# A change to a kernel

A Trainium2 kernel in raw Bass. Each change is traced through the code before it is run; then its result is given, and at the end why.

## The inputs

From the reference program:

~~~python
D_MODEL = 1024
BATCH = 1
SEQ = 512
DEPTH = 1
D_MIX = D_MODEL
SB_HEADS = 8
SB_HEAD_DIM = 64
SB_WIDTH = SB_HEADS * SB_HEAD_DIM
RW_HEADS = 8
RW_HEAD_DIM = 64
RW_WIDTH = RW_HEADS * RW_HEAD_DIM
LORA_W = 64
LORA_A = 64
LORA_G = 128
RW_IN = 3 * RW_WIDTH + LORA_W + LORA_A + LORA_G
SB_IN = 3 * SB_WIDTH
N_IN = SB_IN + RW_IN
Q_BLOCK = 128
N_GROUPS = 4
EXPERTS_PER_GROUP = 8
N_EXPERTS = N_GROUPS * EXPERTS_PER_GROUP
TOP_K_IN_GROUP = 2
D_EXPERT = 256
RMS_EPS = 1e-6
GN_EPS = 64e-5
HEAD_DIM = 64
A_Q_HEADS = 8
A_KV_HEADS = 2
A_WINDOW = 128
B_GROUPS = ((128, 1), (512, 4), (2048, 16))
B_HEADS_PER_GROUP = 8
A_WIDTH = A_Q_HEADS * HEAD_DIM
B_WIDTH = B_HEADS_PER_GROUP * HEAD_DIM
N_BRANCHES = 2
N_BUCKETS = 32
MAX_DISTANCE = 1024
REL_HEADS = A_Q_HEADS + len(B_GROUPS) * B_HEADS_PER_GROUP
IN_WIDTH = sum(PROJ_SIZES)
EPS = 1e-6
NEG_INF = -1e30
_drawn_inputs = setup_inputs
def setup_inputs(seed=0):
    out = dict(first_inputs(seed))
    for name, value in second_inputs(seed + 1).items():
        if name != "x":
            out[name + "_2"] = value
    return out
def setup_inputs(seed=0):
    import zlib
    import numpy as np
    out = dict(_drawn_inputs(seed))
    spreads = {}
    factors = {'sb_out_g': 3.172,
     'rw_w2': 4.104,
     'rw_a0': 3.041,
     'rw_k_k': 3.72,
     'rw_k_a': 4.116,
     'rw_ln_w': 3.579,
     'rw_ln_b': 4.055,
     'router_grp_b': 6.473,
     'router_exp_b': 5.078,
     'final_norm_g': 2.838,
     'norm_gain_2': 8.0,
     'q_norm_a_2': 8.0,
     'k_norm_a_2': 8.0,
     'q_norm_b_2': 8.0,
     'k_norm_b_2': 8.0,
     'sink_a_2': 8.0,
     'b_merge_2': 8.0}
    for name, (base, spread) in spreads.items():
        noise = np.random.default_rng([zlib.crc32(name.encode()), seed]).standard_normal(out[name].shape)
        drawn = base * np.exp(spread * noise) if base else spread * noise
        out[name] = jnp.asarray(drawn.astype(out[name].dtype))
    for name, factor in factors.items():
        out[name] = (out[name] * factor).astype(out[name].dtype)
    return out
~~~

## The kernel

This version passes the check below. Parts that the changes do not touch are left out, as marked.

~~~python
from contextlib import ExitStack
import numpy as np
import concourse.bass as bass
from concourse import mybir
F32 = mybir.dt.float32
F32R = mybir.dt.float32r
I32 = mybir.dt.int32
ALU = mybir.AluOpType
ACT = mybir.ActivationFunctionType
AX_X = mybir.AxisListType.X
P = 128
S = 512
# ... lines 13 to 15 left out
NH = 8
HD = 64
HW = NH * HD
FT = HW // P
SB_IN = 3 * HW
RW_IN = 3 * HW + 64 + 64 + 128
RT = RW_IN // P
# ... lines 23 to 25 left out
NEG = -1e30
LOG_BITS = 30
CH = 64
# ... lines 29 to 34 left out
CAP = 64
NB = 6
FRESH = 3
GB, YB = 3, 3
LAG = 6
FC = DE // P
# ... lines 41 to 49 left out
class Scope:
# ... lines 51 to 61 left out
    def sb(self, name, shape, dt=F32):
        return self.stack.enter_context(self.nc.sbuf_tensor(name, shape, dt))
# ... lines 64 to 67 left out
    def sem(self, name):
        self.own.append(self.nc.alloc_semaphore(name))
        return self.own[-1]
    def sems(self, name, n):
        return [self.sem(f"{name}{i}") for i in range(n)]
# ... lines 73 to 76 left out
def make_masks(pool, made, const):
    n = [0]
    def step(ins):
        n[0] += 1
        ins.then_inc(made, 1)
        pool.wait_ge(made, n[0])
    cm = const["causal"]
    step(pool.memset(cm[:, :, :], 1.0))
# ... lines 85 to 98 stand in the diff
        step(pool.memset(lv, 0.0))
        v = lv.rearrange("p (b h x) -> p b h x", h=2, x=m)[:, :, 0, :]
        step(pool.memset(v, 1.0))
        nb = P // (2 * m)
        step(pool.affine_select(out=v, in_=v, fill=0.0, base=-m, pattern=[[-2 * m, nb], [0, m]],
                                compare_op=ALU.is_ge, channel_multiplier=1))
        step(pool.affine_select(out=v, in_=v, fill=0.0, base=2 * m, pattern=[[2 * m, nb], [0, m]],
                                compare_op=ALU.is_gt, channel_multiplier=-1))
    for b in (0, CH):
        step(pool.tensor_copy(const["level"][b:b + CH, :, :], wide[b:b + CH, :, b:b + CH]))
        step(pool.tensor_copy(const["chunk_causal"][b:b + CH, :, :], cm[b:b + CH, :, b:b + CH]))
        step(pool.tensor_copy(const["eye"][b:b + CH, :], const["ident"][b:b + CH, b:b + CH]))
class Setup:
    def __init__(self, s, A, const, bank):
        self.A, self.const, self.bank = A, const, bank
# ... lines 114 to 116 left out
    def load(self, sp, first, last):
# ... lines 118 to 128 left out
    def make(self, pool):
        const, ident = self.const, self.const["ident"]
        n = [0]
        def step(ins):
            n[0] += 1
            ins.then_inc(self.made, 1)
            pool.wait_ge(self.made, n[0])
        step(pool.memset(ident[:, :], 0.0))
        step(pool.affine_select(out=ident[:, :], in_=ident[:, :], compare_op=ALU.not_equal, fill=1.0, base=0,
                                pattern=[[-1, P]], channel_multiplier=1))
# ... lines 139 to 146 left out
    def turn(self, pe):
        pe.wait_ge(self.made, 2)
        pe.wait_ge(self.loaded, 16 * len(PARAM_ROWS))
        pe.transpose(self.bank[:, 0:P], self.rows[:, :], self.const["ident"][:, :]).then_inc(self.turned, 1)
    def pad(self, dve):
        dve.memset(self.rows[:, :], 0.0).then_inc(self.padded, 1)
    def copy(self, dve):
        const, par = self.const, self.const["par"]
# ... lines 155 to 158 left out
        dve.tensor_scalar(const["one_minus_mu"][:, :], par[:, mu:mu + RT], -1.0, 1.0, ALU.mult, ALU.add).then_inc(self.copied, 1)
        ka = PARAM_AT["rw_k_a"]
        dve.tensor_scalar(const["one_minus_ka"][:, :], par[:, ka:ka + FT], -1.0, 1.0, ALU.mult, ALU.add).then_inc(self.copied, 1)
        dve.wait_ge(self.copied, 3)
class Features:
    def __init__(self, s, tag, src, scale, gain, dst, const, banks, diag):
        self.src, self.scale, self.gain, self.dst, self.const, self.banks = src, scale, gain, dst, const, banks
# ... lines 166 to 168 left out
    def scales(self, dve):
        for c in range(TT):
            dve.tensor_scalar(self.diag[:, c, :], self.const["ident"][:, :], self.scale[:, c:c + 1], None, ALU.mult).then_inc(self.diag_ready, 1)
# ... lines 172 to 182 left out
    def high(self, act, k):
        act.wait_ge(self.turned, k + 1)
        act.activation(self.dst[0][:, k, :], self.banks[k % len(self.banks)][:, :], ACT.Copy, scale=self.gain_col(k)).then_inc(self.high_st, 1)
    def low(self, dve, k):
        dve.wait_ge(self.high_st, k + 1)
        dve.scalar_tensor_tensor(out=self.dst[1][:, k, :], in0=self.banks[k % len(self.banks)][:, :], scalar=self.gain_col(k),
                                 in1=self.dst[0][:, k, :], op0=ALU.mult, op1=ALU.subtract).then_inc(self.low_st, 1)
UNIT = 256
def first_weights(s, A, raw):
    w = A["w_in"].rearrange("l (k p) n -> p (l k) n", p=P)
    cols = [SB_IN + UNIT * i for i in range(RW_IN // UNIT)] + [UNIT * i for i in range(SB_IN // UNIT)]
    return SplitWeights(s, "w_in", w, cols, UNIT, raw=raw).place_parts(s)
class EarlyFeatures:
    def __init__(self, s, A, const, um, tmp, banks, H, made):
        self.made = made
        self.A, self.const, self.um, self.tmp, self.banks, self.H = A, const, um, tmp, banks, H
# ... lines 199 to 201 left out
        self.loaded, self.started, self.lora, self.squared, self.summed, self.bounded = (
            s.sem("early_" + n) for n in ("lora_loaded", "chunk_starts", "lora_inputs", "kk_squared", "kk_summed", "kk_bounded"))
# ... lines 204 to 214 left out
    def lora_inputs(self, act, mixed):
        act.preload_act_table_set("sigmoid_and_others")
        act.wait_ge(mixed, RT)
        act.activation(self.um[0:64, 3 * FT, :], self.um[0:64, 3 * FT, :], ACT.Tanh).then_inc(self.lora, 1)
        act.activation(self.um[:, 3 * FT + 1, :], self.um[:, 3 * FT + 1, :], ACT.Sigmoid).then_inc(self.lora, 1)
    def squares(self, act, f):
        if f >= 2:
            act.wait_ge(self.summed, f - 1)
# ... lines 223 to 259 left out
    def step(self, dve, ins):
        self.n += 1
        ins.then_inc(self.dv, 1)
        dve.wait_ge(self.dv, self.n)
# ... lines 264 to 275 left out
        self.step(dve, dve.scalar_tensor_tensor(out=cum3, in0=ends, scalar=-0.5, in1=cum3, op0=ALU.mult, op1=ALU.add))
# ... lines 277 to 323 left out
        const["wide_level"] = s.sb("wide_level", [P, LEVELS, P])
# ... lines 325 to 342 left out
            def _(sp):
                sp.wait_ge(setup.padded, 1)
                setup.load(sp, 0, 8)
                wts.load(sp, 0)
                setup.load(sp, 8, len(PARAM_ROWS))
                wts.load(sp, 1)
                for i in range(2, NU):
                    wts.load(sp, i)
                    if i == 3:
                        early.load(sp)
# ... lines 353 to 400 left out
            def _(pool):
                setup.make(pool)
                make_masks(pool, masks_made, const)
                early.make_starts(pool)
# ... lines 405 to 496 left out
    for _ in range(n):
# ... lines 498 to 503 left out
class SplitWeights:
    def __init__(self, s, tag, w, cols, unit, used=None, raw=None, first=None, first_in=None):
        self.w, self.cols, self.unit, self.used = w, cols, unit, used
# ... lines 507 to 510 left out
        self.first, self.first_in = first, first_in
        self.loaded = s.sems(tag + "_loaded", 2)
        self.high, self.low = s.sem(tag + "_high_ready"), s.sem(tag + "_low_ready")
    def place_parts(self, s):
        both = [s.sb(f"{self.tag}_{n}", [P, 2, KC, self.unit], F32R) for n in ("high", "low")]
# ... lines 516 to 519 left out
    def load(self, sp, n):
        if n >= 2:
            sp.wait_ge(self.low, n - 1)
        sp.dma_start(self.slot(n), self.w[:, :, self.cols[n]:self.cols[n] + self.unit]).then_inc(self.loaded[n % 2], 16)
    def split_high(self, act, n):
# ... lines 525 to 530 left out
        else:
            act.wait_ge(self.loaded[n % 2], 16 * (n // 2 + (1 if n % 2 or self.first is None else 0)))
        act.activation(self.part[0][n % 2], self.slot(n), ACT.Copy).then_inc(self.high, 1)
    def split_low(self, dve, n):
# ... lines 535 to 538 left out
        dve.wait_ge(self.high, n + 1)
        dve.tensor_tensor(self.part[1][n % 2], self.slot(n), self.part[0][n % 2],
                          ALU.subtract).then_inc(self.low, 1)
# ... lines 542 to 545 left out
    def first_low(self, dve, k, high, made):
        dve.wait_ge(high, k + 1)
        dve.tensor_tensor(self.part[1][0][:, k, :], self.raw[0][:, k, :], self.part[0][0][:, k, :], ALU.subtract).then_inc(made, 1)
    def wait(self, pe, n):
        pe.wait_ge(self.low, n + 1)
    def parts(self, n, k, cols):
        return [p[n % 2][:, k, cols] for p in self.part]
def par_col(const, i):
    return const["par"][:, i:i + 1]
def stick_breaking(nc, const, qk, v, raw, um, R, H):
    OFF = [0, 512, 1024, 896]
    N = 1280
    COLS = (slice(2 * S, N), slice(S, 2 * S), slice(0, S))
    with Scope(nc) as s:
# ... lines 560 to 619 stand in the diff
                        pe.wait_ge(raw_ready, f - 1)
                    else:
                        pe.wait_ge(bonus_st, FT)
                    if f == FT - 1:
                        pe.wait_ge(norm.logged, 1)
                    for i in blocks:
                        for b in range(2):
                            m = pe.matmul(avt[f % 2][b * HD:(b + 1) * HD, i * P:S], v[:, i, (2 * f + b) * HD:(2 * f + b + 1) * HD],
                                          blk(wt[:, (2 * f + b) % 4, :], i), start=(i == 0), stop=(i == TT - 1))
# ... lines 629 to 635 left out
                for h in range(NH):
                    suffix(h)
                    if h >= 2:
                        values(h // 2 - 1, (0,) if h % 2 == 0 else (1, 2, 3))
                    if h + 2 < NH:
                        scores(h + 2)
                    if h == NH - 2:
                        pe.wait_ge(raw_ready, 2)
                        norm.sum(pe, 0, avt[1][:, :])
                        pe.wait_ge(w_ready, 3 * (NH - 1))
                        norm.sum(pe, 1, zt[0][:, 0:S])
                values(FT - 1, (0,))
                values(FT - 1, (1, 2, 3))
            @block.vector
            def _(dve):
                def softplus(h):
# ... lines 652 to 699 stand in the diff
                def weights(h):
# ... lines 701 to 707 stand in the diff
                for h in range(NH):
                    if h + 1 < NH:
                        log_rest(h + 1)
# ... lines 711 to 719 left out
                    if h == NH - 2:
                        norm.log(act, 0, avt[1][:, :])
                        norm.log(act, 1, zt[0][:, 0:S])
                        norm.inverse(act, 0)
                        norm.inverse(act, 1)
                act.wait_ge(av_ready, NH)
                act.activation(raw[:, FT - 1, :], avt[(FT - 1) % 2][:, :], ACT.Copy).then_inc(raw_ready, 1)
class HeadNorm:
    def __init__(self, s, const, x, tiles):
        self.const, self.x, self.first = const, x, tiles[0]
        self.sq, self.rs = s.sb(f"sbn_sq{tiles[0]}", [P, len(tiles), S]), s.sb(f"sbn_rstd{tiles[0]}", [P, len(tiles), S])
        self.squared, self.summed, self.logged, self.rstd, self.scaled = (
            s.sem(f"heads{tiles[0]}_{n}") for n in ("squares", "sums", "logs", "rstd", "scaled"))
    def square(self, act, f):
        act.activation(self.sq[:, f - self.first, :], self.x[:, f, :], ACT.Square).then_inc(self.squared, 1)
    def sum(self, pe, f, out):
        i = f - self.first
        pe.wait_ge(self.squared, i + 1)
        pe.matmul(out, self.const["heads"][:, :], self.sq[:, i, :], start=True, stop=True).then_inc(self.summed, 1)
    def log(self, act, f, sums):
        i = f - self.first
        act.wait_ge(self.summed, i + 1)
# ... lines 742 to 751 left out
def rwkv_chunks(nc, A, const, um, R, scratch, heads):
    G = 2 * TT
    vT = um[:, 2 * FT:3 * FT, :]
    with Scope(nc) as s:
        tok = s.sb("token_side", [P, 2, TT, 5, P])
        KK, BV, V, B, K = range(5)
        sc = s.sb("chunk_scores", [P, 2, G, 4, CH])
# ... lines 759 to 770 left out
        u_ready, u_st = s.sems("u_ready", 2), s.sems("u_stored", 2)
        xu_ready, ux_ready = s.sems("xu_ready", 2), s.sems("ux_ready", 2)
        x_st, xt_st = s.sems("x_stored", 2), s.sems("xt_stored", 2)
# ... lines 774 to 778 left out
        ident, eye = const["ident"][:, :], const["eye"]
# ... lines 780 to 794 left out
        with nc.Block() as block:
            @block.sync
            def _(sp):
                sp.dma_start(R["g2"], A["rw_g2"][0]).then_inc(g2_in, 16)
                sp.wait_ge(g2_in, 16)
            @block.tensor
            def _(pe):
                def scores(f):
# ... lines 803 to 806 left out
                    for r in range(2):
                        if f % 2:
                            pe.wait_ge(sc_st, 4 * (f - 1) + 2 * r + 2)
                        for p in (2 * r, 2 * r + 1):
                            for j, src in enumerate((R["bh"], R["kh"])):
                                for h, hs in halves:
                                    for odd in range(2):
                                        at = (p % 2) * 4 * CH + j * 2 * CH
# ... lines 815 to 883 left out
                def outputs(f):
# ... lines 885 to 887 left out
                    for g in range(G):
                        p, at = g // 2, (g // 2) * 2 * CH
# ... lines 890 to 895 left out
                def states(f):
# ... lines 897 to 900 left out
                    for g in range(G):
                        p, at = g // 2, (g // 2) * 2 * HD
# ... lines 903 to 932 left out
            def _(pool):
                for p in range(2):
                    pool.memset(u[p], 0.0).then_inc(zeroed, 1)
                for n in range(2, LEVELS * (FT // 2)):
                    old, new = (n - 2) % LEVELS, n % LEVELS
                    for q in range(2):
                        pool.wait_ge(ux_ready[q], n - 1)
                        if old == 0:
                            pool.wait_ge(x_st[q], (LEVELS - 1) * (n // LEVELS) + 1)
                    pool.memset(stale(u[new % 2], old, new), 0.0).then_inc(zeroed, 1)
            @block.scalar
            def _(act):
# ... lines 945 to 968 left out
                def store_states(f):
                    for h, hs in halves:
                        act.wait_ge(m_st, 2 * f + h + 1)
                        for p in range(TT):
                            c, at = 2 * p + h, p * 2 * HD + HD
# ... lines 974 to 997 left out
            def _(dve):
                def mask_scores(f):
                    mask = const["chunk_causal"][:, :, :].rearrange("p k t -> p (k t)").unsqueeze(1).to_broadcast([P, 2, 4 * CH])
# ... lines 1001 to 1087 left out
            def _(sp):
                for n in range(2):
                    next_w.load(sp, n)
# ... lines 1091 to 1133 left out
                        dve.scalar_tensor_tensor(out=state(c + 1, f), in0=z_bank[f][:, 0:HD], scalar=R["step"][:, f, c:c + 1],
                                                 in1=mn[:, f, c, 1, :], op0=ALU.mult, op1=ALU.add).then_inc(zs, 1)
# ... lines 1136 to 1163 left out
            def _(act):
                act.preload_act_table_set("natural_log_exp_and_others")
                for f in range(FT):
                    act.wait_ge(gate_ready, f + 1)
                    act.activation(R["gate"][:, f, :], g_bank[f % 2][:, :], ACT.Copy).then_inc(gate_st, 1)
                for i in range(FT):
                    act.wait_ge(cent, i + 1)
                    if i >= 2:
                        act.wait_ge(var, i - 1)
                    act.activation(sq[:, i % 2, :], xc[:, i % 2, :], ACT.Square).then_inc(sqd, 1)
                    act.wait_ge(var, i + 1)
                    if i >= 2:
                        act.wait_ge(fin, 3 * (i - 2) + 1)
                    act.activation(rs[:, i % 2, :], v_bank[i % 2][:, :], ACT.Ln, scale=1.0 / HD, bias=const["gn_eps"][:, :]).then_inc(lg, 1)
                    act.wait_ge(lg, i + 1)
                    act.activation(rs[:, i % 2, :], rs[:, i % 2, :], ACT.Exp, scale=-0.5).then_inc(rstd, 1)
def out_projection(nc, const, wts, xT, h, tag, out=None, early=None):
    NU = len(wts.cols)
    with Scope(nc) as s:
        if early is None:
            wts.place_parts(s)
            x_parts = [s.sb(f"{tag}_x_{n}", [P, KC, S], F32R) for n in ("high", "low")]
# ... lines 1186 to 1194 left out
        with nc.Block() as block:
            @block.sync
            def _(sp):
# ... lines 1198 to 1221 left out
                if out is not None:
                    for u in range(NU):
                        cols = slice(u * UNIT, (u + 1) * UNIT)
# ... lines 1225 to 1261 left out
            def _(act):
                for k in range(KC):
                    act.activation(x[0][k], xT[:, k, :], ACT.Copy).then_inc(x_high, 1)
                    wts.first_high(act, k, w_high)
                act.sem_inc(wts.high)
                wts.split_high(act, 1)
                if head:
                    act.preload_act_table(ACT.Sqrt)
                for u in range(NU):
                    wts.split_high(act, u + 2)
                    if head:
                        for k in (2 * u, 2 * u + 1):
                            head.store(act, k)
                        head.square(act, u, added)
                if head:
                    head.scale(act)
            @block.gpsimd
            def _(pool):
                if head:
                    head.constants(pool)
                    pool.wait_ge(x_low, KC)
                    head.lists.first_gather(pool)
            @block.vector
            def _(dve):
                for k in range(KC):
                    dve.wait_ge(x_high, k + 1)
                    dve.tensor_tensor(x[1][k], xT[:, k, :], x[0][k], ALU.subtract).then_inc(x_low, 1)
                    wts.first_low(dve, k, w_high, w_low)
                dve.wait_ge(w_low, KC)
                dve.sem_inc(wts.low)
                for u in range(NU):
                    wts.split_low(dve, u + 1)
                    for c in range(TT):
                        dve.wait_ge(ready, TT * u + c + 1)
                        dst = h[:, c, u * UNIT:(u + 1) * UNIT]
                        dve.tensor_tensor(dst, banks[(TT * u + c) % nb][:, 0:UNIT], dst, ALU.add).then_inc(added, 1)
                if head:
                    head.finish(dve)
                    head.choose(dve)
# ... lines 1301 to 1303 left out
        self.A, self.M, self.const, self.h = A, M, const, h
# ... lines 1305 to 1310 left out
        self.lt, self.at = self.hT[0:NL, 0, :], self.hT[:, 1, :].rearrange("p (j n) -> p j n", j=2 * TT)
# ... lines 1312 to 1324 left out
        self.both = s.sb("expert_both", [P, TT, NE])
# ... lines 1326 to 1362 left out
    def score(self, pe, k):
        if k == 0:
            pe.wait_ge(self.loaded, 64)
        pe.wait_ge(self.stored, k + 1)
        pe.matmul(self.l_bank[0:NL, :], self.w[:, k, :], self.hT[:, k % 2, :], start=(k == 0), stop=(k == KC - 1)).then_inc(self.scored, 1)
# ... lines 1368 to 1395 left out
        both = self.both[:, :, :].rearrange("p c e -> p (c e)")
# ... lines 1397 to 1424 left out
        def step(ins):
            n[0] += 1
            ins.then_inc(self.dv, 1)
            dve.wait_ge(self.dv, n[0])
# ... lines 1429 to 1442 left out
        step(dve.scalar_tensor_tensor(out=sel[:, :, :], in0=hot[0][:, :, :], scalar=NEG, in1=sel[:, :, :], op0=ALU.mult, op1=ALU.add))
# ... lines 1444 to 1517 left out
        at = s.sb("at_place", [P, 2 * TT, CAP])
# ... lines 1519 to 1552 left out
            def _(sp):
                last = rounds(sp)
                with sp.Fori(0, last) as rnd:
                    for e in range(NE - NB + 1):
                        if e < NE - NB:
                            sp.wait_ge(gu, rnd * NE + e + 1)
                            load_matrix(sp, A, M, "gate", e % NB, e + NB)
                            load_matrix(sp, A, M, "up", e % NB, e + NB)
                        if e:
                            sp.wait_ge(y_r, rnd * NE + e)
                            load_matrix(sp, A, M, "down", (e - 1) % NB, e - 1 + NB)
                    sp.wait_ge(y_r, rnd * NE + NE)
                    sp.sem_inc(seen_sp)
                    with sp.If(rnd + 1 < last):
                        for j in range(NB):
                            load_expert(sp, A, M, j, j)
                sp.dma_start(M["second_w"], second_columns(A)[0][:, :, second_columns(A)[1][0]:second_columns(A)[1][0] + UNIT]).then_inc(const["second_w_in"], 16)
                sp.dma_start(fin_g, A["final_norm_g"].rearrange("(a d) -> a d", a=1).broadcast_to([P, D])).then_inc(gain_in, 16)
                sp.wait_ge(places_free, last + 1)
                for c in range(TT):
                    sp.dma_start(yg[c], rows[:, c, :, :]).then_inc(got[c], 16)
# ... lines 1574 to 1759 left out
COL = {"qa": 0, "ka": 512, "va": 640, "qb": 768, "kb": 2304, "vb": 3840, "ga": 5376, "gb": 5888, "mg": 6400}
class BiasRows:
    def __init__(self, s, A, const, room, bank):
        self.A, self.const, self.bank = A, const, bank
# ... lines 1764 to 1796 left out
    cols = list(range(dilated, COL["ga"], UNIT)) + list(range(0, local, UNIT)) + list(range(local, dilated, UNIT))
    return A["w_in_2"].rearrange("l (k p) n -> p (l k) n", p=P), cols
def second_weights(s, A, const, first):
    w, cols = second_columns(A)
# ... lines 1801 to 1808 left out
def project_second(nc, A, const, hT, T, wts):
# ... lines 1810 to 1835 left out
    with Scope(nc) as s:
        sq, rs = (T["scratch"][:, i * 2 * S:(i + 1) * 2 * S].rearrange("p (b t) -> p b t", b=2) for i in range(2))
        sq_part = [s.sb(f"qk_sq_{n}", [P, b, S], F32R) for n, b in (("high", 2), ("low", 1))]
        bank = [s.ps(f"proj_ps{i}") for i in range(NBANK)]
        sums = [s.ps(f"qk_sum_ps{i}") for i in range(2)]
# ... lines 1841 to 1847 left out
        squared, summed, logged, rstd, gained, qk_st = (s.sem("head_norm_" + n) for n in ("squared", "summed", "logged", "rstd", "gained", "stored"))
        with nc.Block() as block:
            @block.sync
            def _(sp):
                rows = T["v_dram"].rearrange("(c p) w -> p c w", p=P)
                early = 2 * HW // UNIT
                bias.load(sp)
                for u in range(1, len(wts.cols)):
                    wts.load(sp, u)
                    if u == 2:
                        bias.store(sp)
                    if 3 <= u < early + 3:
                        cols = slice((u - 3) * UNIT, (u - 2) * UNIT)
                        sp.wait_ge(v_st, plain.index(last_job[u - 3]) + 1)
                        sp.dma_start(rows[:, :, cols], T["v12"][:, :, cols]).then_inc(T["v12_written"], 16)
                    if u == early + 4:
                        sp.wait_ge(T["v12_written"], 16 * early)
                        sp.wait_ge(bias.stored, 64)
                        load_bias(sp, const, T["band0"], 0, 0, 3 * P, T["band0_in"])
                sp.wait_ge(v_st, len(plain))
                for half in range(2):
                    to, frm = slice(half * CH, (half + 1) * CH), slice((1 - half) * CH, (2 - half) * CH)
                    sp.dma_start(T["v0"][to, 0, :], T["v0_plain"][to, half * (TT - 1), :]).then_inc(T["v0_in"], 16)
                    sp.dma_start(T["v0"][to, 1:TT, :], T["v0_plain"][frm, half:half + TT - 1, :]).then_inc(T["v0_in"], 16)
            @block.tensor
            def _(pe):
# ... lines 1874 to 1895 left out
                for n, (u, kind, x, dst, gain, perm) in enumerate(jobs):
# ... lines 1897 to 1912 left out
                    else:
                        cols, nc_ = (slice(P, 2 * P), TT) if kind == "va" else (slice(0, UNIT), 2)
# ... lines 1915 to 1954 left out
            def _(pool):
                for i in range(len(normed)):
                    pool.wait_ge(sq_high, i + 1)
                    if i:
                        pool.wait_ge(summed, i)
                    pool.tensor_tensor(sq_part[1][:, 0, :], sq[:, i % 2, :], sq_part[0][:, i % 2, :], ALU.subtract).then_inc(sq_low, 1)
            @block.vector
            def _(dve):
# ... lines 1963 to 1970 left out
                for m, (u, *_) in enumerate(jobs):
# ... lines 1972 to 1983 left out
                    if kind == "ka":
                        for head in range(2):
                            at = slice(head * HD, (head + 1) * HD)
# ... lines 1987 to 1993 left out
def windowed_attention(nc, const, T, next_w):
    HU = 4
    units = [(g, i, q) for g in range(3) for i in range(TT) for q in range(2)]
    NU = len(units)
    W = 3 * P
    with Scope(nc) as s:
        sc = s.sb("scores", [P, 2, HU, W])
# ... lines 2001 to 2026 left out
        def blocks(g, i):
# ... lines 2028 to 2033 left out
        def part(g, i, q, h, what):
            if g == 0:
                return (nm, dn)[what][:, 2 * i + q, h:h + 1]
            dst, at = (T["y0"], T["y12"])[g - 1], HW + what * NH + HU * q + h
            return dst[:, i, at:at + 1]
        with nc.Block() as block:
            @block.sync
            def _(sp):
                load_bias(sp, const, T["band1"], 1, CH, 2 * P, tiled[0])
                for k in range(2):
                    load_bias(sp, const, T["classes"][:, :, k * P:(k + 1) * P], 2 + k, 0, P, tiled[1 + k])
                sp.wait_ge(biased, HU * units.index((1, 0, 0)))
                sp.dma_start(T["v12"][:, :, :], T["v_dram"].rearrange("(t c) w -> t c w", c=CLS)).then_inc(v12_in, 16)
                sp.wait_ge(used, HU * units.index((2, 0, 0)))
                next_w.load(sp, 0)
                for c in range(CLS):
                    sp.wait_ge(o_st, units.index((2, c, 1)) + 1)
                    sp.dma_start(T["part_dram"].rearrange("(t c) w -> c t w", c=CLS)[c], T["y12"][:, c, :]).then_inc(class_out, 16)
                sp.wait_ge(class_out, 16 * CLS)
            @block.vector
            def _(dve):
                def step(ins):
                    n_small[0] += 1
                    ins.then_inc(small, 1)
                    dve.wait_ge(small, n_small[0])
                def bias(u, h):
# ... lines 2060 to 2071 left out
                    elif g == 1:
                        at = lo - (i * P - CH)
                        tile = T["band1"][:, head, at:at + w]
                    else:
                        at = lo - (i - 1) * P
# ... lines 2077 to 2116 left out
            def _(pe):
                def scores(n):
# ... lines 2119 to 2126 left out
                    for k in range(2 if g == 2 else 1):
                        for odd in range(2):
                            at = slice(odd * HD, (odd + 1) * HD)
# ... lines 2130 to 2183 left out
            def _(act):
                act.preload_act_table_set("natural_log_exp_and_others")
                for u in range(NU):
                    g, i, q = units[u]
                    w = width(u)
                    for h in range(HU):
                        act.wait_ge(biased, HU * u + h + 1)
                        act.activation(sc[:, u % 2, h, 0:w], sc[:, u % 2, h, 0:w], ACT.Exp, scale=-1.0, bias=part(g, i, q, h, 0),
                                       accum_out=part(g, i, q, h, 1)).then_inc(p_ready, 1)
                    if 2 <= u < 2 + TT:
                        act.activation(const["h"][:, u - 2, :], const["h"][:, u - 2, :], ACT.Copy, scale=const["fin_rstd"][:, u - 2:u - 1])
                    if g == 0:
                        act.wait_ge(less, u + 1)
                        act.activation(ex[:, u, :], ex[:, u, :], ACT.Exp).then_inc(sunk, 1)
# ... lines 2198 to 2214 left out
        def step(ins):
            n[0] += 1
            ins.then_inc(self.st, 1)
            dve.wait_ge(self.st, n[0])
# ... lines 2219 to 2240 left out
def gate_weights(s, A, raw):
    first = COL["ga"] // UNIT
# ... lines 2243 to 2247 left out
def gate_and_merge(nc, A, const, hT, T, merged, wts, next_w):
# ... lines 2249 to 2252 left out
    with Scope(nc) as s:
# ... lines 2254 to 2279 left out
        bank = [s.ps(f"gate_ps{i}") for i in range(NBANK)]
# ... lines 2281 to 2287 left out
        with nc.Block() as block:
            @block.sync
            def _(sp):
                for n in range(NU):
                    if n:
                        wts.load(sp, n)
                    if n == 0:
                        groups.load(sp)
                    if n == NU - 2:
                        sp.wait_ge(turned, 2 * FT)
                        next_w.load(sp, 0)
                    if n < 2:
                        sp.dma_start(bw[n][:, :, :], (wa, wb)[n]).then_inc(b_in, 16)
# ... lines 2301 to 2416 left out
            def _(dve):
# ... lines 2418 to 2423 left out
                def branch_low(f):
                    dve.wait_ge(yh_st, f + 1)
                    dve.tensor_tensor(y_low[:, f, :], yT[:, f, :], y_high[f], ALU.subtract).then_inc(yl_st, 1)
                def weight_low(t, b):
                    cols = slice(t * P, (t + 1) * P)
                    dve.wait_ge(bh_st, 2 * t + b + 1)
                    dve.tensor_tensor(bw_low[b][:, :, cols], bw[b][:, :, cols], bw_high[:, t % 2, b, :, :], ALU.subtract).then_inc(bl_st, 1)
# ... lines 2431 to 2466 left out
def second_block(nc, A, const, out, keys):
    with Scope(nc) as b2:
# ... lines 2469 to 2489 left out
        with Scope(nc) as s:
# ... lines 2491 to 2502 left out
            T["classes"] = s.sb("class_bias", [P, NH, 2 * P])
# ... lines 2504 to 2511 left out
def program(nc, A, out):
    Scope.ended = []
    with Scope(nc) as g:
        const = {"h": g.sb("h", [P, TT, D]), "ident": g.sb("ident", [P, P]), "par": g.sb("params", [P, N_PARAMS]),
                 "heads": g.sb("heads", [P, P]), "heads_exact": g.sb("heads_exact", [P, P], F32R),
                 "head_gains": g.sb("head_gains", [P, 4]), "sink": g.sb("sink", [P, NH]),
                 "bias_dram": nc.dram_tensor("bias_rows_dram", (4, NH, SKEW, 512), F32, kind="Internal").ap(),
                 "factors": g.sb("token_factors", [P, 2, TT]),
                 "second_w_in": g.sem("second_w_loaded"),
                 "eps": g.sb("eps", [P, 1]), "gn_eps": g.sb("gn_eps", [P, 1]), "log_shift": g.sb("log_shift", [P, 1]),
# ... lines 2522 to 2529 stand in the diff
             "group_exp": once.sb("group_exp", [P, TT, NG]), "second_exp": once.sb("second_exp", [P, TT]),
             "weights": once.sb("route_weights", [P, 2, TT]), "rounds": once.sb("rounds", [P, 1], I32),
             "xn_dram": nc.dram_tensor("ffn_in_dram", (S, D), F32, kind="Internal").ap(),
# ... lines 2533 to 2539 left out
        with Scope(nc) as moe:
            M["weights_in"] = moe.sems("gate_and_up_loaded", NB)
            M["down_in"] = moe.sems("down_loaded", NB)
# ... lines 2543 to 2551 left out
            with Scope(nc) as b1:
# ... lines 2553 to 2557 left out
                with Scope(nc) as mid:
                    const.update({"level": mid.sb("level", [P, LEVELS, CH]),
                                  "chunk_causal": mid.sb("chunk_causal", [P, 4, CH]), "eye": mid.sb("eye", [P, CH])})
                    um = mid.sb("um", [P, RT, S])
                    b_hat, sums = mid.sb("b_hat", [P, FT, S]), mid.sb("chunk_sums", [P, FT * NC])
                    kr = scratch.rearrange("p (a i t) -> p a i t", a=2, t=P)
                    mid_decay, steps = mid.sb("mid_decay", [P, FT * NC]), mid.sb("chunk_steps", [P, FT, NC - 1])
                    R = {"gate": part[2].rearrange("p (f t) -> p f t", f=FT), "bonus": um[:, 0:FT, :], "kr": kr, "bh": b_hat,
                         "kh": um[:, FT:2 * FT, :], "mid": mid_decay[:, :], "step": steps[:, :, :]}
# ... lines 2567 to 2573 stand in the diff
                            xnT = [s.sb("mixer_in_high", [P, KC, S], F32R), s.sb("mixer_in_low", [P, KC, S], F32R)]
                            wts = first_weights(s, A, raw)
                            project_first(nc, A, xnT, um, qk, v, const, wts, H)
                        stick_breaking(nc, const, qk, v, mixT[:, 0:FT, :], um, R, H)
# ... lines 2578 to 2629 left out
~~~

## The check

Each version is built for the chip and then run in the instruction-level simulator with its race detector on. The run must end, and the outputs must be finite and agree with the reference within bounds. A version can fail by a data race, a semaphore race, a deadlock, NaN or inf, wrong values, a read of memory that it has not written, or a refusal by the build. The simulator fills memory that was never written with NaN and refuses most reads of bytes that still belong to an earlier tile. The race detector takes semaphore waits and drains, with what follows from them, as order. Queue order serves between TensorE's matmuls and transposes, except in the row-tile case below; on another engine it does not order a compute instruction's write after an earlier compute instruction's read, whatever the distance. It also counts as data races, when nothing orders them, two engines on one PSUM bank and 32-partition quadrant, reads included; two matmuls from different row tiles of one tiling mode into one bank and quadrant; and two Pool instructions in which different Q7 cores both read or both write the same 16 partitions, the cores being counted from each operand's start partition. A wait on an engine's compute instruction covers its earlier compute instructions. Most reads of SBUF or PSUM bytes last written under another tensor's name are refused, padding included.

## Change 1, to the kernel above

~~~diff
--- before.py
+++ after.py
@@ -85,14 +85,17 @@
     for k in range(4):
         step(pool.affine_select(out=cm[:, k, :], in_=cm[:, k, :], fill=0.0, base=0, pattern=[[1, P]],
                                 compare_op=(ALU.is_gt, ALU.is_ge)[k % 2], channel_multiplier=-1))
-    step(pool.memset(const["neg_causal"][:, :], 0.0))
-    step(pool.affine_select(out=const["neg_causal"][:, :], in_=const["neg_causal"][:, :], fill=NEG, base=0,
+    wide = const["wide_level"]
+    step(pool.memset(wide[:, 0, :], 0.0))
+    step(pool.affine_select(out=wide[:, 0, :], in_=wide[:, 0, :], fill=NEG, base=0,
                             pattern=[[1, P]], compare_op=ALU.is_gt, channel_multiplier=-1))
-    step(pool.memset(const["minus_ones"][:, :], -1.0))
-    step(pool.memset(const["suffix"][:, :], -1.0))
-    step(pool.affine_select(out=const["suffix"][:, :], in_=const["suffix"][:, :], fill=0.0, base=0,
+    step(pool.memset(wide[:, 1, :], -1.0))
+    step(pool.memset(wide[:, 2, :], -1.0))
+    step(pool.affine_select(out=wide[:, 2, :], in_=wide[:, 2, :], fill=0.0, base=0,
                             pattern=[[-1, P]], compare_op=ALU.is_ge, channel_multiplier=1))
-    wide = const["wide_level"]
+    for k, name in enumerate(("neg_causal", "minus_ones", "suffix")):
+        step(pool.tensor_copy(const[name][:, :], wide[:, k, :]))
+    step(pool.tensor_copy(const["ident_exact"][:, :], const["ident"][:, :]))
     for l in range(LEVELS):
         m = 1 << l
         lv = wide[:, l, :]
@@ -560,60 +563,91 @@
         zt = [s.stack.enter_context(nc.psum_tensor(f"z_ps{i}", [P, 3 * 512], F32)) for i in range(2)]
         avt = [s.ps(f"av_ps{i}") for i in range(2)]
         ln = s.sb("ln_rest", [P, 2, N])
-        spl = s.sb("softplus", [P, 2, N])
+        spl = s.sb("softplus", [P, N])
+        spl_part = [s.sb(f"softplus_{n}", [P, 2, N], F32R) for n in ("high", "low")]
+        swapped = s.sb("qk_swapped", [P, 2, FT - 1, S])
         wt = s.sb("stick_weights", [P, 4, N])
-        acc = s.sb("later_sums", [P, 2, 3 * P])
         z_ready = s.sem("z_ready")
         abs_ready = s.sem("abs_ready")
         e_ready = s.sem("exp_ready")
         l_ready = s.sem("log_ready")
         sp_ready = s.sem("softplus_ready")
-        masked = s.sem("softplus_masked")
-        summed = s.sem("later_keys_summed")
+        high_ready, low_ready = s.sem("softplus_high_ready"), s.sem("softplus_low_ready")
+        swap_in = s.sems("qk_swapped_in", FT)
         suf_ready = s.sem("suffix_ready")
-        neg_ready = s.sem("diagonal_masked")
         w_ready = s.sem("stick_weights_ready")
         av_ready = s.sem("stick_av_ready")
         raw_ready = s.sem("stick_out_ready")
         norm = HeadNorm(s, const, raw, (0, 1))
         bz, bonus_st, steps = s.sem("bonus_summed"), s.sem("bonus_ready"), s.sem("steps_ready")
         vT = um[:, 2 * FT:3 * FT, :]
-        def diagonals(t):
-            return [t[:, 0:2 * S].rearrange("p (a n) -> p a n", a=2)[:, :, 0:P],
-                    t[:, OFF[3]:OFF[3] + 2 * P].rearrange("p (a n) -> p a n", a=2)]
-        def twice(mask):
-            return mask.unsqueeze(1).to_broadcast([P, 2, P])
         def blk(t, i, t0=None, t1=TT):
             t0 = i if t0 is None else t0
             return t[:, OFF[i] + (t0 - i) * P:OFF[i] + (t1 - i) * P]
         with nc.Block() as block:
+            @block.sync
+            def _(sp):
+                for f in range(1, FT):
+                    for b in range(2):
+                        to, frm = slice(b * HD, (b + 1) * HD), slice((1 - b) * HD, (2 - b) * HD)
+                        sp.dma_start(swapped[to, :, f - 1, :], qk[frm, f:2 * FT:FT, :]).then_inc(swap_in[f], 16)
             @block.tensor
             def _(pe):
                 def scores(h):
-                    f, b = h // 2, HD * (h % 2)
-                    for n, blocks in enumerate(((2,), (1, 3), (0,))):
-                        if h >= 2:
-                            pe.wait_ge(w_ready, 3 * (h - 2) + n + 1)
-                        for i in blocks:
-                            m = pe.matmul(blk(zt[h % 2], i), qk[b:b + HD, FT + f, i * P:(i + 1) * P], qk[b:b + HD, f, i * P:S],
-                                          start=(i != 3), stop=True, skip_group_check=True)
-                    m.then_inc(z_ready, 1)
+                    f, b, z = h // 2, h % 2, zt[h % 2]
+                    def score(i, other):
+                        if other and f:
+                            at = slice((1 - b) * HD, (2 - b) * HD)
+                            q, k = (swapped[at, n, f - 1, :] for n in range(2))
+                        else:
+                            at = slice(b * HD, (b + 1) * HD)
+                            q, k = (qk[at, n * FT + f, :] for n in range(2))
+                        return pe.matmul(blk(z, i), k[:, i * P:(i + 1) * P], q[:, i * P:S],
+                                         start=(i != 3), stop=True, skip_group_check=True)
+                    def hide(out, n):
+                        return pe.matmul(out, const["ident_exact"][:, :],
+                                         const["neg_causal"][:, :].unsqueeze(1).to_broadcast([P, n, P]) if n > 1 else const["neg_causal"][:, :],
+                                         start=False, stop=True, skip_group_check=True)
+                    if h % 2 == 0 and f:
+                        pe.wait_ge(swap_in[f], 32)
+                    if h >= 2:
+                        pe.wait_ge(w_ready, 3 * (h - 2) + 2)
+                    score(2, False)
+                    score(1, True)
+                    score(3, True)
+                    hide(z[:, 2 * S:2 * S + P], 1)
+                    hide(z[:, S:S + 2 * 3 * P].rearrange("p (a n) -> p a n", a=2)[:, :, 0:P], 2).then_inc(z_ready, 1)
+                    if h >= 2:
+                        pe.wait_ge(w_ready, 3 * (h - 2) + 3)
+                    score(0, False)
+                    hide(z[:, 0:P], 1).then_inc(z_ready, 1)
                 def suffix(h):
-                    pe.wait_ge(masked, 2 * (h + 1))
-                    z, sp = zt[h % 2], spl[:, h % 2, :]
+                    z = zt[h % 2]
                     def add(out, name, x):
                         return pe.matmul(out, const[name][:, :], x, start=False, stop=True, skip_group_check=True)
-                    add(blk(z, 2), "suffix", blk(sp, 2))
-                    add(blk(z, 2, 3), "minus_ones", blk(sp, 3)).then_inc(suf_ready, 1)
-                    add(blk(z, 1), "suffix", blk(sp, 1))
-                    add(blk(z, 3), "suffix", blk(sp, 3))
-                    add(blk(z, 1, 2, 3), "minus_ones", blk(sp, 2, 2, 3))
-                    pe.wait_ge(summed, 3 * h + 1)
-                    add(blk(z, 1, 3), "minus_ones", acc[:, h % 2, 0:P]).then_inc(suf_ready, 1)
-                    add(blk(z, 0), "suffix", blk(sp, 0))
-                    add(blk(z, 0, 1, 2), "minus_ones", blk(sp, 1, 1, 2))
-                    pe.wait_ge(summed, 3 * h + 3)
-                    add(blk(z, 0, 2), "minus_ones", acc[:, h % 2, P:3 * P]).then_inc(suf_ready, 1)
+                    def last(sp):
+                        add(blk(z, 2), "suffix", blk(sp, 2))
+                        return add(blk(z, 2, 3), "minus_ones", blk(sp, 3))
+                    def middle(sp):
+                        add(z[:, S:2 * S], "suffix", sp[:, S:2 * S])
+                        add(blk(z, 1, 2), "minus_ones", blk(sp, 2))
+                        return add(blk(z, 1, 3), "minus_ones", blk(sp, 3))
+                    def first(sp):
+                        add(blk(z, 0), "suffix", blk(sp, 0))
+                        add(blk(z, 0, 1), "minus_ones", blk(sp, 1))
+                        add(blk(z, 0, 2), "minus_ones", blk(sp, 2))
+                        return add(blk(z, 0, 3), "minus_ones", blk(sp, 3))
+                    high, low = (x[:, h % 2, :] for x in spl_part)
+                    pe.wait_ge(high_ready, 2 * h + 1)
+                    last(high)
+                    pe.wait_ge(low_ready, 2 * h + 1)
+                    last(low).then_inc(suf_ready, 1)
+                    pe.wait_ge(high_ready, 2 * h + 2)
+                    middle(high)
+                    first(high)
+                    pe.wait_ge(low_ready, 2 * h + 2)
+                    middle(low).then_inc(suf_ready, 1)
+                    first(low).then_inc(suf_ready, 1)
                 def values(f, blocks):
                     pe.wait_ge(w_ready, 3 * (2 * f + 2))
                     if f >= 2:
@@ -652,48 +686,36 @@
                     dve.wait_ge(l_ready, h + 1)
                     if h >= 2:
                         dve.wait_ge(suf_ready, 3 * (h - 1))
-                    dve.scalar_tensor_tensor(out=spl[:, h % 2, :], in0=zt[h % 2][:, 0:N], scalar=0.0, in1=ln[:, h % 2, :],
-                                             op0=ALU.max, op1=ALU.add).then_inc(sp_ready, 1)
-                def mask(h):
-                    z, neg = zt[h % 2], const["neg_causal"][:, :]
-                    last = z[:, S:S + 2 * 3 * P].rearrange("p (a n) -> p a n", a=2)[:, :, 0:P]
-                    for n, (d, m) in enumerate(((z[:, 2 * S:2 * S + P], neg), (last, twice(neg)), (z[:, 0:P], neg))):
-                        dve.wait_ge(suf_ready, 3 * h + n + 1)
-                        dve.tensor_tensor(d, d, m, ALU.add).then_inc(neg_ready, 1)
+                    for n, cols in enumerate((slice(OFF[3], N), slice(0, OFF[3]))):
+                        x, high, low = spl[:, cols], spl_part[0][:, h % 2, cols], spl_part[1][:, h % 2, cols]
+                        if h:
+                            dve.wait_ge(low_ready, 2 * (h - 1) + n + 1)
+                        dve.scalar_tensor_tensor(out=x, in0=zt[h % 2][:, cols], scalar=0.0, in1=ln[:, h % 2, cols],
+                                                 op0=ALU.max, op1=ALU.add).then_inc(sp_ready, 1)
+                        dve.wait_ge(sp_ready, 2 * h + n + 1)
+                        dve.tensor_copy(high, x).then_inc(high_ready, 1)
+                        dve.wait_ge(high_ready, 2 * h + n + 1)
+                        dve.tensor_tensor(low, x, high, ALU.subtract).then_inc(low_ready, 1)
                 dve.tensor_tensor(R["bh"][:, :, :], R["bh"][:, :, :], H["cum"], ALU.mult).then_inc(steps, 1)
                 for f in range(FT):
                     dve.wait_ge(bz, f + 1)
                     dve.tensor_tensor(R["bonus"][:, f, :], avt[f % 2][:, :], vT[:, f, :], ALU.mult).then_inc(bonus_st, 1)
                 mid = R["mid"].rearrange("p (f c) -> p f c", c=NC)
                 dve.tensor_tensor(R["step"], mid[:, :, 0:NC - 1], mid[:, :, 1:NC], ALU.mult).then_inc(steps, 1)
-                softplus(0)
                 for h in range(NH):
-                    mask(h)
-                    if h + 1 < NH:
-                        softplus(h + 1)
+                    softplus(h)
                 norm.scale(dve, 0)
                 norm.scale(dve, 1)
-            @block.gpsimd
-            def _(pool):
-                for h in range(NH):
-                    pool.wait_ge(sp_ready, h + 1)
-                    sp, a = spl[:, h % 2, :], acc[:, h % 2, :]
-                    for d in diagonals(sp):
-                        pool.tensor_tensor(d, d, twice(const["causal"][:, 0, :]), ALU.mult).then_inc(masked, 1)
-                    pool.wait_ge(masked, 2 * (h + 1))
-                    pool.tensor_tensor(a[:, 0:P], blk(sp, 2, 3), blk(sp, 3), ALU.add).then_inc(summed, 1)
-                    pool.tensor_tensor(a[:, P:2 * P], blk(sp, 1, 2, 3), blk(sp, 2, 2, 3), ALU.add).then_inc(summed, 1)
-                    pool.wait_ge(summed, 3 * h + 1)
-                    pool.tensor_tensor(a[:, 2 * P:3 * P], blk(sp, 1, 3), a[:, 0:P], ALU.add).then_inc(summed, 1)
             @block.scalar
             def _(act):
                 def log_rest(h):
                     x = ln[:, h % 2, :]
-                    act.wait_ge(z_ready, h + 1)
                     if h >= 2:
-                        act.wait_ge(sp_ready, h - 1)
-                    act.activation(x, zt[h % 2][:, 0:N], ACT.Abs).then_inc(abs_ready, 1)
-                    act.wait_ge(abs_ready, h + 1)
+                        act.wait_ge(sp_ready, 2 * (h - 1))
+                    for n, cols in enumerate((slice(S, N), slice(0, S))):
+                        act.wait_ge(z_ready, 2 * h + n + 1)
+                        act.activation(x[:, cols], zt[h % 2][:, cols], ACT.Abs).then_inc(abs_ready, 1)
+                    act.wait_ge(abs_ready, 2 * h + 2)
                     act.activation(x, x, ACT.Exp, scale=-1.0).then_inc(e_ready, 1)
                     act.wait_ge(e_ready, h + 1)
                     act.activation(x, x, ACT.Ln, bias=1.0).then_inc(l_ready, 1)
@@ -701,7 +723,7 @@
                     if h >= 4:
                         act.wait_ge(av_ready, 2 * ((h - 4) // 2 + 1))
                     for n, cols in enumerate(COLS):
-                        act.wait_ge(neg_ready, 3 * h + n + 1)
+                        act.wait_ge(suf_ready, 3 * h + n + 1)
                         act.activation(wt[:, h % 4, cols], zt[h % 2][:, cols], ACT.Exp).then_inc(w_ready, 1)
                 act.preload_act_table_set("natural_log_exp_and_others")
                 log_rest(0)
@@ -2522,8 +2544,7 @@
                  "x_loaded": g.sems("x_loaded", TT)}
         const.update({"fin_rstd": const["factors"][:, 0, :], "second_scale": const["factors"][:, 1, :]})
         once = g.stack.enter_context(Scope(nc))
-        const.update({"causal": once.sb("causal", [P, 4, P]), "minus_ones": once.sb("minus_ones", [P, P]),
-                      "one_minus_mu": once.sb("one_minus_mu", [P, RT]), "one_minus_ka": once.sb("one_minus_ka", [P, FT]),
+        const.update({"causal": once.sb("causal", [P, 4, P]), "one_minus_mu": once.sb("one_minus_mu", [P, RT]), "one_minus_ka": once.sb("one_minus_ka", [P, FT]),
                       "ones": once.sb("ones", [P, P])})
         M = {"gate": [], "up": [], "down": [], "places": once.sb("places", [P, 2, TT]), "marks": once.sb("place_marks", [P, 2 * TT, 2, NE]),
              "place_row": once.sb("place_row", [P, CAP]), "gain": once.sb("ffn_gain", [P, KC]),
@@ -2567,7 +2588,7 @@
                     H = {"kr": kr, "mid": R["mid"], "kkn": mixT[:, 0:FT, :], "sig": mixT[:, FT:2 * FT, :], "cum": part[2].rearrange("p (f t) -> p f t", f=FT),
                          "rate": b_hat[:, :, :], "ends": sums[:, :]}
                     with Scope(nc) as sc:
-                        const.update({"neg_causal": sc.sb("neg_causal", [P, P]), "suffix": sc.sb("suffix", [P, P])})
+                        const.update({n: sc.sb(n, [P, P], F32R) for n in ("neg_causal", "minus_ones", "suffix", "ident_exact")})
                         qk = sc.sb("qk", [P, 2 * FT, S])
                         v = sc.sb("v", [P, TT, HW])
                         with Scope(nc) as s:
~~~

### Trace

1. The diff, in order.
- `make_masks`: the three F32 masks are formed in `wide[:, 0..2, :]` and copied by Pool into `neg_causal`, `minus_ones`, `suffix`; `ident_exact` is copied from `ident`.
- `stick_breaking` buffers: `spl` becomes [P, 1280]; new `spl_part` (two F32R tiles [P, 2, 1280]) and `swapped` [P, 2, 3, 512]; `acc` is removed. Semaphores `high_ready`, `low_ready`, `swap_in[0..3]` arrive; `masked`, `summed`, `neg_ready` go.
- A sync queue copies `qk` halves across.
- PE: `scores` takes the other half for blocks 1 and 3 and adds the mask by `hide`; `suffix` runs on high and low parts.
- DVE: `softplus` in two column pieces, `mask` gone. The Pool body is gone. ACT: Abs in two pieces, weights wait on `suf_ready`.
- Allocation: four F32R masks in `sc`; `minus_ones` leaves `once`.

2. Are the masks written, under their names, before use? `sc` is opened before `project_first`, so the tiles exist when `make_masks` runs. Every Pool operation passes through `step`, which increments `made` and waits for its own count, so `tensor_copy(const[name], wide[:, k, :])` sees completed fills and the later `memset(lv, 0.0)` follows the copies. `ident` is finished in `setup.make`, which also waits per step. `wide_level` has `LEVELS` planes, one per power of two for the 64-wide chunk, so index 2 exists. Four extra increments reach `made`.

3. Are the F32R operands legal? The copies write F32R from F32, so the values are produced in that dtype; -1, 0 and 1 are exact, and any rounding of -1e30 is harmless. `hide` and `add` pair F32R with F32R, while `score` pairs F32 with F32. Pool writing F32R appears already in `sq_part[1]`, and DVE subtracting an F32R tile into F32R appears in `split_low`.

4. Does `swapped` carry the right heads? For b=0 the DMA writes partitions 0:64 from `qk` 64:128; for b=1 the reverse. `qk[frm, f:2*FT:FT, :]` picks planes f and 4+f, query and key, matching [64, 2, 512]. In `score`, head b reads `swapped` at half 1-b, which holds `qk` half b. Correct. Each f has two DMAs on its own semaphore, so 32 is the full total and no partial count can satisfy it. The odd head follows on the same PE queue. f=0 never reads `swapped`, so plane f-1 stays in 0..2. DMA and PE both only read `qk`.

5. Score banks. `OFF` gives block 0 at 0:512 (bank 0), block 1 at 512:896 and block 3 at 896:1024 (bank 1), block 2 at 1024:1280 (bank 2). Block 1 has start=True, and block 3 has start=False. The Trainium skill's PSUM page says that start clears the bits of the whole bank, so block 3 overwrites and `hide` then adds. The rearranged output has halves of 384 columns from 512, selecting 512:640 and 896:1024: both diagonals, in one bank. The other two calls take 1024:1152 and 0:128.

6. Do different row tiles meet in a bank? For h=2 (f=1, b=0), block 2 uses rows 0:64 in bank 2, blocks 1 and 3 rows 64:128 in bank 1, block 0 rows 0:64 in bank 0. Within a bank only one 64-row tile writes; `hide` has K=128, another tiling mode. Bank 1 was written from rows 0:64 at h=0, but `w_ready >= 2` stands between. Heads 0 and 1 use different `zt` tiles.

7. Reuse of `zt`. Weights follow banks 2, 1, 0. At h=2 the waits are 2, freeing banks 2 and 1, then 3, freeing bank 0. At h=7 they are 17 and 18. ACT may still read bank 0 while PE writes banks 1 and 2; different banks do not collide.

8. ACT Abs. `z_ready` counts 2h+1 after banks 1 and 2, 2h+2 after bank 0. Columns 512:1280 are read first while PE writes only bank 0. `abs_ready` 2h+2 precedes the in-place Exp. For `ln` reuse at h=2, `sp_ready >= 2` means both pieces of softplus(0); at h=7, 12 means both of softplus(5).

9. DVE softplus. Piece 0 is 896:1280, piece 1 is 0:896. For h=0 counts go 1 then 2 on all three semaphores; for h=7, 15 then 16. Could single-buffered `spl` be overwritten under a reader? At h=1, `low_ready >= 1` covers the subtraction of the same columns and, as an earlier DVE instruction, the copy. `spl_part[h % 2]` has PE as reader: `suf_ready >= 3*(h-1)` at h=2 is 3, the last matmul of suffix(0). RAW from x to high and high to low each has its own wait, as the vector page demands.

10. Suffix against DVE reads. `last(high)` waits `high_ready` 2h+1 and writes bank 2 only; DVE piece 1 reads banks 0 and 1. `middle` and `first` wait 2h+2, after DVE has left the tile. Every source of `last` lies in 896:1280. Collisions are excluded.

11. Suffix shapes and values. `z[:, 512:1024]` with `sp[:, 512:1024]` covers both diagonal bands of bank 1. 640:896 takes 256 columns of block 2; 768:896 takes block 3. Bank 0 takes 384, 256 and 128 columns of blocks 1, 2, 3. The old `acc` sums are thus added term by term. Was the removed causal multiply needed? Masked z is -1e30 before softplus, so Abs, Exp(-1e30)=0, Ln(1)=0 and max(z,0)=0 give zero. The later weight Exp gives 0, with no inf.

12. Do weights read finished banks? `suf_ready` 3h+1 follows `last(low)`, 3h+2 `middle(low)`, 3h+3 `first(low)`. After 3h+1 PE writes only banks 1 and 0; after 3h+2 only bank 0. The high passes are earlier.

13. Cycle search. suffix(h) needs softplus(h), which needs log_rest(h), issued before weights(h-1). log_rest(h+1) needs scores(h+1), issued after suffix(h-1), and weights(h-1), earlier on ACT. softplus(h) needs only suffix(h-2). At h=6 PE waits for 21 on `w_ready`, met by weights(6), whose suffix is already issued. No cycle. The norm's use of `zt[0]` bank 0 follows that wait.

14. Space. The stick scope changes by -5120 +20480 +12288 -3072 = +24576 bytes, plus 512 for `ident_exact`. The total cannot be formed, as the outer and expert allocations are left out. The preceding scope holds 32 KiB of `xnT` and 32 KiB of weight parts beside the same outer tiles, against about 75 KiB here. Whether `minus_ones` is used outside `sc` is also unseen.

15. Weighing. No printed line gives a race, a cycle or a wrong value. The riskiest new access is PE writing bank 2 during the softplus of the other piece, closed by `pe.wait_ge(high_ready, 2 * h + 1)` and the split at `OFF[3]`. Residual doubt is SBUF space and F32R building rules. The forecast is a pass.

Verdict before the run: it passes the check (chance of passing: 80 in 100).

### Result

The version passed the check. It also gave the right result on a Trainium2 chip.

## Why change 1 passed

A near version failed with a data race:

~~~text
PsumBankConflict: PSUM bank conflict (core 0): PE WRITE(z_ps0) and the earlier PE WRITE(z_ps0) both use PSUM bank 1, partitions 0-31, and nothing orders them: the earlier instruction is PE instruction #803 and engine PE is only synchronized with PE instructions through #797. PSUM collision: two Tensor Engine matmuls from different row tiles (stationary operands at SBUF partitions 64 and 0, tiling mode 64x128) write the same PSUM bank quadrant (partitions 0-127 and 0-127) without ordering. The PE array runs different row tiles of one tiling mode concurrently; on trn2 this is NRT error 1004 (PSUM_COLLISION) at 4 or more fp32 columns per matmul and silently wrong sums at 1-2 columns.
[cut]
~~~

From that version to this one:

~~~diff
--- before.py
+++ after.py
@@ -615,5 +615,5 @@
                     score(2, False)
                     score(1, True)
-                    score(3, False)
+                    score(3, True)
                     hide(z[:, 2 * S:2 * S + P], 1)
                     hide(z[:, S:S + 2 * 3 * P].rearrange("p (a n) -> p a n", a=2)[:, :, 0:P], 2).then_inc(z_ready, 1)
~~~

The easiest place to break is bank 1 of each `zt` tile. Block 1 (columns 512:896) and block 3 (896:1024) share it, and this change makes the row half depend on `other`. The rule, given by the message and by the Trainium skill's PSUM page, is that two matmuls from different row tiles of one tiling mode may not write one bank and quadrant unordered; queue order is not enough.

From f=1 on, `score(1, True)` reads `swapped` at `at = slice((1 - b) * HD, (2 - b) * HD)`. With `score(3, True)` block 3 reads the same half, so both writes to bank 1 come from one row tile. Blocks 2 and 0 use the half of `b`, in banks 2 and 0, which they have to themselves.

The near version had `score(3, False)`. For an even head with f of 1 or more, block 1 then starts at partition 64 and block 3 at 0, back to back with no wait. That fits the message: stationary operands at "64 and 0", mode 64x128, `z_ps0` bank 1. Which head it was is likely h=2, the first such head in `zt[0]`; the message does not name it.

For h=0 `if other and f` is false, so all blocks use rows 0:64. Before the bank is rewritten at h=2, `pe.wait_ge(w_ready, 3 * (h - 2) + 2)` intervenes. This version also passed on the chip; the near one on a chip is not run.

The trace in hindsight. The forecast was right. Steps 5 and 6 decided it: they place blocks 1 and 3 in bank 1, take both from rows 64:128 at h=2, and find the `w_ready` wait of 2 between heads 0 and 2. The counts hold on recount: 17 and 18 at h=7, 12 for `sp_ready`, 21 for the norm, +24576 bytes in the scope.

Step 2 rested on the left-out value of `LEVELS`; step 13 on the partly left-out ACT loop; step 14 on an unformed space total and unseen uses of `minus_ones`. The pass settles that the build accepts the space and the F32R operands.

To carry over. When a change sends some matmuls of a PSUM tile to the other partition half, list the blocks by bank and check that all unordered writes of one tiling mode into one bank and quadrant come from one row tile, including blocks that share a bank such as 1 and 3 here.
